# A change to a kernel

A Trainium2 kernel in raw Bass. Each change is traced through the code before it is run; then its result is given, and at the end why.

## The inputs

From the reference program:

~~~python
D_MODEL = 2048
BATCH = 1
SEQ = 256
DEPTH = 2
DEC_BATCH = 8
DEC_SEQ = 16
PAST_LEN = 128
CHUNK = 64
N_EVEN = (DEPTH + 1) // 2
N_ODD = DEPTH // 2
EPS = 1e-6
A_HEADS = 4
A_WIDTH = D_MODEL
A_HEAD_DIM = A_WIDTH // A_HEADS
GMLP_CHUNK = 128
B_HEADS = 8
B_DK = D_MODEL // B_HEADS
B_DV = D_MODEL // B_HEADS
B_WIDTH = B_HEADS * B_DV
ROPE_BASE = 10000.0
C_HEADS = 8
C_DK = D_MODEL // C_HEADS
C_DV = 2 * C_DK
C_WIDTH = C_HEADS * C_DV
GLA_RANK = 16
GLA_GATE_NORM = 16.0
GLA_BLOCK = 16
E_SPLITS = [A_WIDTH, A_WIDTH, A_WIDTH, B_HEADS * B_DK, B_HEADS * B_DK, B_WIDTH, B_WIDTH]
E_IN = sum(E_SPLITS)
E_MIX = A_WIDTH + B_WIDTH
O_SPLITS = [C_HEADS * C_DK, C_HEADS * C_DK, C_WIDTH, C_WIDTH, GLA_RANK]
O_IN = sum(O_SPLITS)
O_MIX = C_WIDTH
kernel_name = 'streaming_gmlp_retnet_gla_adaln'
_drawn_inputs = setup_inputs
def setup_inputs(seed: int = 0) -> dict:
    key = jax.random.key(seed)
    ks = jax.random.split(key, 24)
    f32 = jnp.float32
    nrm = lambda k, shape, s: jax.random.normal(k, shape, f32) * s
    return {
        'x_prompt': nrm(ks[0], (BATCH, SEQ, D_MODEL), 1.0),
        'x_sample': nrm(ks[1], (DEC_BATCH, DEC_SEQ, D_MODEL), 1.0),
        'state_ret': nrm(ks[2], (N_EVEN, DEC_BATCH, B_HEADS, B_DK, B_DV), B_DK ** -0.5),
        'state_gla': nrm(ks[3], (N_ODD, DEC_BATCH, C_HEADS, C_DK, C_DV), C_DK ** -0.5),
        'c_prompt': nrm(ks[4], (BATCH, D_MODEL), 1.0),
        'c_sample': nrm(ks[5], (DEC_BATCH, D_MODEL), 1.0),
        'norm_g': 1.0 + nrm(ks[6], (DEPTH, D_MODEL), 0.02),
        'w_mod': nrm(ks[7], (DEPTH, D_MODEL, 3 * D_MODEL), D_MODEL ** -0.5),
        'b_mod': nrm(ks[8], (DEPTH, 3 * D_MODEL), 0.02),
        'w_in_e': nrm(ks[9], (N_EVEN, D_MODEL, E_IN), D_MODEL ** -0.5),
        'gmlp_ln_g': 1.0 + nrm(ks[10], (N_EVEN, A_WIDTH), 0.02),
        'gmlp_ws': nrm(ks[11], (N_EVEN, A_HEADS, GMLP_CHUNK, GMLP_CHUNK), GMLP_CHUNK ** -0.5),
        'gmlp_bs': 1.0 + nrm(ks[12], (N_EVEN, A_HEADS, GMLP_CHUNK), 0.02),
        'ret_norm_g': 1.0 + nrm(ks[13], (N_EVEN, B_DV), 0.02),
        'w_out_e': nrm(ks[14], (N_EVEN, E_MIX, D_MODEL), E_MIX ** -0.5),
        'w_in_o': nrm(ks[15], (N_ODD, D_MODEL, O_IN), D_MODEL ** -0.5),
        'w_gk2': nrm(ks[16], (N_ODD, GLA_RANK, C_HEADS * C_DK), GLA_RANK ** -0.5),
        'b_gk': nrm(ks[17], (N_ODD, C_HEADS * C_DK), 0.02),
        'gla_norm_g': 1.0 + nrm(ks[18], (N_ODD, C_DV), 0.02),
        'w_out_o': nrm(ks[19], (N_ODD, O_MIX, D_MODEL), O_MIX ** -0.5),
        'final_g': 1.0 + nrm(ks[20], (D_MODEL,), 0.02),
    }
def setup_inputs(seed=0):
    import zlib
    import numpy as np
    out = dict(_drawn_inputs(seed))
    spreads = {}
    factors = {'gmlp_ln_g': 23.303,
     'gmlp_bs': 19.395,
     'ret_norm_g': 27.508,
     'b_gk': 4.852,
     'gla_norm_g': 100.645,
     'final_g': 23.025}
    for name, (base, spread) in spreads.items():
        noise = np.random.default_rng([zlib.crc32(name.encode()), seed]).standard_normal(out[name].shape)
        drawn = base * np.exp(spread * noise) if base else spread * noise
        out[name] = __import__('jax').numpy.asarray(drawn.astype(out[name].dtype))
    for name, factor in factors.items():
        out[name] = (out[name] * factor).astype(out[name].dtype)
    return out
~~~

## The kernel

This version passes the check below. Parts that the changes do not touch are left out, as marked.

~~~python
from contextlib import ExitStack
import numpy as np
import concourse.bass as bass
from concourse import mybir
from concourse.alu_op_type import AluOpType as ALU
F32 = mybir.dt.float32
F32R = mybir.dt.float32r
U8 = mybir.dt.uint8
ACT = mybir.ActivationFunctionType
P = 128
D = 2048
KT = D // P
NB = 8
LS = 16
NT = 3
NTOK = NT * P
SMP = 2 * P
W = 512
PAST = 128
A_HEADS, B_HEADS, C_HEADS = 4, 8, 8
DK = 256
DVB, DVC = 256, 512
KH = DK // P
RANK = 16
GATE = 1 / 16.0
EPS = 1e-6
NC9 = 1 + NB
# ... lines 28 to 35 left out
N_MOD = 24
PANEL = [(0, q // 2 + 4 * (q % 2)) for q in range(8)] + [
    (0, 8), (1, 0), (1, 1), (0, 9), (0, 10), (0, 11), (1, 8), (1, 9),
    (1, 2), (1, 3), (1, 4), (1, 5), (1, 6), (1, 7), (1, 10), (1, 11)]
GATES = [q for q in range(N_MOD) if PANEL[q][1] >= 8]
# ... lines 41 to 55 left out
YB = 8
# ... lines 57 to 60 left out
def build(nc, a, consts, outs):
    y_p, y_s, ret_p, ret_s, gla_p, gla_s, gmlp_v = outs
    gate_dram = nc.dram_tensor("gate_rows", [2, NC9, D], F32, kind="Internal").ap()
# ... lines 64 to 70 left out
    with ExitStack() as ctx:
        def sb(name, shape, dt=F32):
            return ctx.enter_context(nc.sbuf_tensor(name, shape, dt))
# ... lines 74 to 79 left out
        SC = bank("scores", [P, W])
        OB = [bank("mixed0", [P, W]), bank("mixed1", [P, W])]
        raw = [sb(f"raw{j}", [P, GK, W]) for j in range(NSLOT)]
        whi = [sb(f"whi{j}", [P, GK, W], F32R) for j in range(NSLOT)]
        wlo = [sb(f"wlo{j}", [P, GK, W], F32R) for j in range(NSLOT)]
        hT = [sb("hT_hi", [P, KT, NTOK], F32R), sb("hT_lo", [P, KT, NTOK], F32R)]
        yT = [sb("yT_hi", [P, YB, NTOK], F32R), sb("yT_lo", [P, YB, NTOK], F32R)]
        x = sb("x", [P, NT, D])
        ident = sb("ident", [P, P])
        sel = sb("sel", [P, NC9])
        modT = sb("modT", [P, 2 * KT, NC9])
        cT = sb("cT", [P, KT, CROW])
        small = sb("small", [P, 32])
        stats = sb("stats", [P, NT, 4, 6])
# ... lines 94 to 100 stand in the diff
        def carve(at, *shape):
            v = work[:, at:at + int(np.prod(shape))]
            if len(shape) == 2:
                v = v.rearrange("p (a b) -> p a b", a=shape[0])
            if len(shape) == 3:
# ... lines 106 to 120 stand in the diff
        va, ug, wz = carve(0, NT, W), carve(1536, NT, W), carve(3072, NT, W)
        ln_g = carve(4608, W)
        wsT = carve(9744, 2, P)
# ... lines 124 to 129 left out
        qkT = carve(3216, 2 * KH, NTOK)
# ... lines 131 to 134 left out
        kob = carve(8080, DK)
        pst = carve(8336, KH, DVB)
        C0 = 8980
        mask_u = carve(C0, P).bitcast(U8)
# ... lines 139 to 146 stand in the diff
        onc = carve(276, NT, W)
        bb = carve(1812, KH, NTOK)
        ktok = carve(1812, NT, DK)
        qd, kd = carve(2580, KH, NTOK), carve(3348, KH, NTOK)
        lev = [carve(4116, KH, 2 * P), carve(4628, KH, 2 * P)]
        pstc = carve(4116, KH, DVC)
        ee = carve(5140, KH, NTOK)
# ... lines 154 to 156 left out
        flat = [t[:, :, :].rearrange("p a b -> p (a b)")[:, 0:KT * RANK].rearrange("p (k c) -> p k c", k=KT) for t in yT]
# ... lines 158 to 160 left out
        out_g = {"gm": carve(6656, 2, W), "rt": carve(5776, 2, W), "last rt": carve(4752, 2, W), "gl": carve(7444, 2, W)}
        names = """passed hi_ready lo_ready w_used acc_full const_in ws_in bs_in x_in c_in ident_done
            cT_full th_done cT_done zero_done ws_zero ws_masked wsT_full wsT_done
            vrow_in vec_full vec_done gb_in gate_out mod_used modsb_done sel_full sel_done ms_done rstd_done diag_done
            xT_full h_prompt h_done hT_hi_done hT_done
# ... lines 166 to 172 stand in the diff
        acc_out = [sem(f"acc_out{t}") for t in range(NT)]
        main_in = [sem(f"main_in{k}") for k in range(2)]
        mod_in = [sem(f"mod_in{k}") for k in range(len(MT))]
        st_in = [sem(f"st_in{i}") for i in range(NST)]
        st_out = [sem(f"st_out{i}") for i in range(NST)]
        def at_least(eng, sm, n):
            if not isinstance(n, int) or n > 0:
                eng.wait_ge(sm, n)
# ... lines 181 to 189 left out
        def mod_bank(q):
            for ps in IN_HEAD:
                for p, qs in enumerate(ps):
                    if q in qs:
                        return (OB[0], OB[1], T[qs.index(q)])[p]
# ... lines 195 to 199 left out
        def up_bank(c, i):
            return (T, OB)[c % 2][i]
        def ret_up_bank(c, i):
            return (T, (OB[0], SC))[c % 2][i]
# ... lines 204 to 276 left out
        def _(sp):
# ... lines 278 to 292 left out
            def load_main(n, src):
                at_least(sp, s["lo_ready"], n - 1)
                sp.dma_start(raw[2 * (n % 2)][:, :, :], src).then_inc(main_in[n % 2], 16)
            def load_batch(q, b):
                layer, p = PANEL[q]
# ... lines 298 to 309 left out
            def start():
                sp.dma_start(crow[0:1, :], a["c_prompt"]).then_inc(s["c_in"], 16)
                sp.dma_start(crow[1:NC9, :], a["c_sample"]).then_inc(s["c_in"], 16)
# ... lines 313 to 336 left out
            def two_projections(w, c0, gap, h):
                def src(k):
# ... lines 339 to 354 left out
            def out(kind, pn, kb, r, ai, yi, oi, last, before, behind=False):
                layer = int(kind == "gl")
                for j in range(NSLOT):
                    load(r, j, wo[layer][:, bass.ds(kb + GK * j, GK), bass.ds(pn * W, W)])
            def finish():
# ... lines 360 to 367 left out
                sp.wait_ge(s["gate_out"], 16 * len(GATES))
# ... lines 369 to 374 left out
        def _(pool):
            def start():
# ... lines 377 to 379 left out
                pool.memset(ident[:, :], 0.0)
                pool.drain()
                pool.affine_select(out=ident[:, :], in_=ident[:, :], compare_op=ALU.not_equal, fill=1.0, base=0,
                                   pattern=[[-1, P]], channel_multiplier=1).then_inc(s["ident_done"], 1)
                pool.dma_start(sel[:, :], consts["sel"]).then_inc(s["const_in"], 16)
                pool.dma_start(vrow[0:96, :], b_m.rearrange("l (c p) -> (l c) p", p=P)).then_inc(s["vrow_in"], 16)
                pool.dma_start(vrow[96:P, :], a["norm_g"].rearrange("l (c p) -> (l c) p", p=P))\
# ... lines 387 to 403 left out
            def low(layer, k):
                pool.wait_ge(s["hT_hi_done"], layer * KT + k + 1)
                pool.tensor_tensor(hT[1][:, k, :], hf[k % 2], hT[0][:, k, :].bitcast(F32),
                                   ALU.subtract).then_inc(s["hT_done"], 1)
            def modulation():
                rsqrt(1)
                for k in range(KT):
                    low(0, k)
            def gate_bias(i):
# ... lines 413 to 426 stand in the diff
                for t in range(NT):
                    pool.wait_ge(acc_out[t], ai + LEAD)
                    pool.tensor_tensor(y[:, t, :], y[:, t, :], gate_tile(t), ALU.mult).then_inc(s["y_done"], 1)
            def gmlp(h, n0, ai, before):
                at_least(pool, s["va_done"], h * NT + LEAD)
# ... lines 432 to 451 left out
            def out(kind, pn, kb, r, ai, yi, oi, last, before, behind=False):
                layer = int(kind == "gl")
                def gate_rows(g):
                    pool.dma_start(g[:, 0, :], gate_dram[layer, 0, bass.ds(pn * W, W)].partition_broadcast(P))\
                        .then_inc(s["g_in"], 16)
                    pool.dma_start(g[:, 1, :], gate_dram[layer, 1:NC9, bass.ds(pn * W, W)]
                                   .rearrange("b (o n) -> b o n", o=1).to_broadcast([NB, LS, W]))\
                        .then_inc(s["g_in"], 16)
                gates = 3 if kind == "gm" and pn == 0 else 4 if layer == 0 else 8
                pool.wait_ge(s["gate_out"], 16 * gates)
# ... lines 462 to 469 left out
                for t in range(2 if last else NT):
                    pool.wait_ge(acc_out[t], ai + 1 + LEAD)
                    xs = x[:, t, bass.ds(pn * W, W)]
                    pool.tensor_tensor(xs, xs, out_tmp[kind][:, t, :], ALU.add).then_inc(s["x_added"], 1)
            def ret_setup():
                pool.wait_ge(s["x_added"], NT * O_RT + LEAD)
                pool.wait_ge(s["mix_done"], NT * A_HEADS + LEAD)
                for dst, src in ((cs, consts["cos"]), (sn, consts["sin"]), (mask01, consts["mask01"]),
                                 (hc_all, consts["hc"]), (ret_g, a["ret_norm_g"][0].partition_broadcast(P))):
                    pool.dma_start(dst, src).then_inc(s["rt_const"], 16)
                gate_store(IN_OUT[1][1])
                pool.wait_ge(s["gate_out"], 16 * len(GATES))
                for dst, src in ((smask, consts["scan_mask"]), (parity, consts["parity"]),
                                 (gla_g, a["gla_norm_g"][0].partition_broadcast(P))):
                    pool.dma_start(dst, src).then_inc(s["gl_const"], 16)
                pool.dma_start(wlr_raw, w_o[:, :, 12288:12288 + RANK]).then_inc(s["lrw_in"], 16)
# ... lines 486 to 504 left out
            def spread_q(q_samples):
                for b2 in range(2):
                    qv = q_samples.rearrange("p k (b c l) -> p k b c l", c=2, l=LS)[:, :, :, b2, :]
                    dst = qmask[:, :, :, :].rearrange("p k (b c) l -> p k b c l", c=2)[:, :, :, b2, LS * b2:LS * b2 + LS]
                    for kt in range(KH):
                        last = pool.tensor_copy(dst[:, kt], qv[:, kt])
                last.then_inc(s["qm_done"], 1)
            def ret(h, r, ai, oi, before, mid):
# ... lines 513 to 519 left out
                spread_q(qkT[:, 0:KH, SMP:NTOK])
# ... lines 521 to 529 left out
                if isinstance(h, int) and h == B_HEADS - 1:
                    pool.wait_ge(s["yb_full"], Y_RT + 2 * YB)
                    g = out_g["last rt"]
                    pool.dma_start(g[:, 0, :], gate_dram[0, 0, 0:W].partition_broadcast(P)).then_inc(s["g_in"], 16)
                    pool.dma_start(g[:, 1, :], gate_dram[0, 1:NC9, 0:W]
                                   .rearrange("b (o n) -> b o n", o=1).to_broadcast([NB, LS, W])).then_inc(s["g_in"], 16)
# ... lines 536 to 538 left out
            def gate_weights(h):
                pool.dma_start(gkw[0:RANK, :], a["w_gk2"][0, :, bass.ds(h * DK, DK)]).then_inc(s["gkw_in"], 16)
                pool.dma_start(gkw[RANK:RANK + 1, :], a["b_gk"][:, bass.ds(h * DK, DK)]).then_inc(s["gkw_in"], 16)
            def gla(h, r, ai, oi, before, mid, first):
# ... lines 543 to 549 stand in the diff
                    gate_weights(0)
                if mid:
                    mid()
                    ai = ai + 4
                pool.wait_ge(s["dec_done"], h * 5 + 1)
                apart(pool)
                spread_q(qd[:, :, SMP:NTOK])
                if not (isinstance(h, int) and h == C_HEADS - 1):
                    pool.wait_ge(s["gk_full"], h * KH + KH + LEAD)
# ... lines 559 to 580 left out
        def _(act):
            def split(r, j):
# ... lines 583 to 585 left out
                act.activation(whi[jj][:, :, :], raw[jj][:, :, :], ACT.Copy).then_inc(s["hi_ready"], 1)
# ... lines 587 to 589 left out
            def split_main(n):
# ... lines 591 to 596 left out
                act.activation(whi[n % NSLOT][:, :, :], main_raw(n), ACT.Copy).then_inc(s["hi_ready"], 1)
            def start():
# ... lines 599 to 602 left out
                act.activation(vecT, OB[0][:, 0:P], ACT.Copy).then_inc(s["vec_done"], 1)
            def panel_out(q):
                act.wait_ge(s["mod_used"], BATCH[q, NBATCH - 1] + 1)
                at_least(act, s["sel_full"], q)
                act.activation(modsb, mod_bank(q)[:, :], ACT.Copy).then_inc(s["modsb_done"], 1)
            def prompt(layer, k):
                act.wait_ge(s["xT_full"], layer * KT + k + 1)
                at_least(act, s["hT_done"], layer * KT + k - 1)
                act.activation(hf[k % 2][:, 0:SMP], XB[k % 2][:, 0:SMP], ACT.Identity,
                               scale=modT[:, KT + k, 0:1], bias=modT[:, k, 0:1]).then_inc(s["h_prompt"], 1)
            def high(layer, k):
                act.wait_ge(s["h_done"], layer * KT + k + 1)
                act.activation(hT[0][:, k, :], hf[k % 2], ACT.Copy).then_inc(s["hT_hi_done"], 1)
            def modulation():
                for m in range(8):
# ... lines 618 to 622 left out
                    if m % 2 == 0:
                        act.wait_ge(s["sel_done"], m)
# ... lines 625 to 627 left out
                        if m in (4, 6):
                            act.wait_ge(s["wsT_full"], m // 2 - 1)
                            act.activation(wsT_all[:, :, m // 2 - 2, :],
                                           OB[0][:, :].rearrange("p (h t) -> p h t", h=A_HEADS),
                                           ACT.Copy).then_inc(s["wsT_done"], 1)
# ... lines 633 to 638 left out
                act.wait_ge(s["sel_done"], 8)
# ... lines 640 to 645 left out
            def turned(before, q0, wide=False):
                kind, h, yi, yb = before
                for q in (q0, q0 + 1):
                    src = turn_bank(kind, q, wide)[:, 0:NTOK].rearrange("p (o n) -> p o n", o=1)
                    act.wait_ge(s["yb_full"], yi + (q + 1))
                    act.activation(yT[0][:, bass.ds(yb + q, 1), :],
                                   src, ACT.Copy, scale=0.5).then_inc(s["yb_hi"], 1)
# ... lines 653 to 704 left out
            def ret(h, r, ai, oi, before, mid):
# ... lines 706 to 712 left out
                for t in range(NT):
                    acc_ready(act, t, ai, r + 1)
                    act.activation(qkr[:, t, :], acc[:, t, :], ACT.Copy).then_inc(acc_out[t], 1)
# ... lines 716 to 725 left out
                for t in range(NT):
                    act.wait_ge(s["qkT_full"], h * NT + (t + 1))
                    if t == 0:
                        at_least(act, s["x_added"], oi * NT + LEAD)
                    act.activation(qkT[:, :, P * t:P * t + P], T[t % 2][:, :].rearrange("p (q n) -> p q n", q=4),
                                   ACT.Copy).then_inc(s["qkT_done"], 1)
# ... lines 732 to 734 left out
                for t in range(NT):
# ... lines 736 to 738 left out
                    act.activation(vb[:, t, :], acc[:, t, 0:DVB], ACT.Copy).then_inc(s["v_done"], 1)
                    act.activation(wb[:, t, :], acc[:, t, DVB:W], ACT.Tanh, scale=0.5).then_inc(s["z_tanh"], 1)
            def gla(h, r, ai, oi, before, mid, first):
                def gates():
                    for kt in range(KH):
                        act.wait_ge(s["gk_full"], h * KH + (kt + 1) + LEAD)
                        act.activation(ee[:, kt, :], OB[kt][:, 0:NTOK], ACT.Abs)
                    act.drain()
                    act.activation(ee, ee, ACT.Exp, scale=-1.0)
                    act.drain()
                    act.activation(ee, ee, ACT.Ln, bias=1.0).then_inc(s["gk_ln"], 1)
# ... lines 750 to 755 stand in the diff
                    split(r, 2)
                    if before:
                        turned(before, 0)
# ... lines 759 to 762 left out
                for t in range(NT):
                    acc_ready(act, t, ai, r + 1)
                    act.activation(vc[:, t, :], acc[:, t, :], ACT.Copy).then_inc(acc_out[t], 1)
                if first:
                    gates()
                def factors():
                    act.wait_ge(s["dif_done"], h * 2 + 1)
                    for sign, dst in ((GATE, qd), (-GATE, kd)):
                        act.activation(dst[:, :, 0:SMP], ee[:, :, 0:SMP], ACT.Exp, scale=sign)
                        last = act.activation(dst[:, :, SMP:NTOK], bb[:, :, SMP:NTOK], ACT.Exp, scale=sign)
                    last.then_inc(s["exp_done"], 1)
# ... lines 774 to 780 left out
                    act.activation(ee[:, :, SMP:NTOK], ee[:, :, SMP:NTOK], ACT.Exp, scale=-GATE)
                    act.activation(eb, bb[:, :, SMP:NTOK].rearrange("p k (b l) -> p k b l", l=LS)[:, :, :, LS - 1],
# ... lines 783 to 808 left out
                act.activation(ktok[:, 0:2, :], T[0][:, :].rearrange("p (t d) -> p t d", t=2), ACT.Copy)\
                   .then_inc(s["kt_done"], 1)
                act.wait_ge(s["kt_full"], h * 2 + 2)
                act.activation(ktok[:, 2, :], T[1][:, 0:DK], ACT.Copy, scale=parity[:, 0:1])
                act.activation(koc, T[1][:, 0:DK], ACT.Copy, scale=parity[:, 1:2]).then_inc(s["kt_done"], 1)
                split(r + 3, 2)
                split(r + 3, 3)
                for t in range(NT):
                    acc_ready(act, t, ai + 1, r + 3)
                    act.activation(vc[:, t, :], acc[:, t, :], ACT.Copy).then_inc(acc_out[t], 1)
                split(r + 4, 0)
                act.wait_ge(s["o_full"], h * 2 + (2 * B_HEADS + 1))
                for t in range(2):
                    act.activation(onc[:, t, :], OB[t][:, :], ACT.Copy).then_inc(s["op_done"], 1)
                for kt in range(KH):
                    act.wait_ge(s["pst_full"], h * KH + (B_HEADS + kt + 1))
                    act.activation(pstc[:, kt, :], T[kt][:, :], ACT.Copy).then_inc(s["pst_done"], 1)
                for j in range(1, NSLOT):
                    split(r + 4, j)
                splits(r + 5)
                for t in range(NT):
                    acc_ready(act, t, ai + 2, r + 5)
# ... lines 831 to 836 stand in the diff
                act.activation(wlr[0], wlr_raw, ACT.Copy).then_inc(s["lrw_hi"], 1)
                act.wait_ge(s["sel_done"], N_MOD)
                for g in range(KT // 2):
                    prompt(1, 2 * g)
                    prompt(1, 2 * g + 1)
                    high(1, 2 * g)
                    high(1, 2 * g + 1)
                    if g:
                        split(r + (g - 1) // NSLOT, (g - 1) % NSLOT)
# ... lines 846 to 852 stand in the diff
                v = lev[n % 2].rearrange("p k (n w) -> p k n w", w=w)
                for kt in range(KH):
                    act.activation(v[:, kt, :, 0:w // 2], v[:, kt, :, 0:w // 2], ACT.Exp, scale=-GATE)
                    last = act.activation(v[:, kt, :, w // 2:w], v[:, kt, :, w // 2:w], ACT.Exp, scale=GATE)
                last.then_inc(s["exp_done"], 1)
# ... lines 858 to 860 left out
        def _(dve):
            def split(r, j):
                jj, rr = (j + AHEAD) % NSLOT, r + (j + AHEAD) // NSLOT
                dve.wait_ge(s["hi_ready"], 4 * rr + (jj + 1))
                dve.tensor_tensor(wlo[jj][:, :, :], raw[jj][:, :, :], whi[jj][:, :, :].bitcast(F32),
                                  ALU.subtract).then_inc(s["lo_ready"], 1)
# ... lines 867 to 869 left out
            def split_main(n):
                j = n % NSLOT
                dve.wait_ge(s["hi_ready"], n + 1)
                dve.tensor_tensor(wlo[j][:, :, :], main_raw(n), whi[j][:, :, :].bitcast(F32),
                                  ALU.subtract).then_inc(s["lo_ready"], 1)
            def start():
# ... lines 876 to 878 left out
                dve.scalar_tensor_tensor(out=cTf, in0=cth, scalar=1.0,
                                         in1=SC[:, 0:KT * NC9].rearrange("p (k c) -> p k c", k=KT),
                                         op0=ALU.add, op1=ALU.mult)
                dve.drain()
                dve.tensor_scalar(cT[:, :, 0:NC9], cTf, 0.5, None, ALU.mult).then_inc(s["cT_done"], 1)
# ... lines 884 to 887 left out
            def norm(pieces, src, n, scale=None):
# ... lines 889 to 896 left out
                dve.tensor_scalar(ms, ms, EPS, None, ALU.add).then_inc(s["ms_done"], 1)
                dve.wait_ge(s["rstd_done"], n + 1)
            def aggregate(pieces, src):
                if src is not None:
                    for t in range(NT):
                        for q in range(pieces):
                            dve.bn_stats(stats[:, t, q, :], src(t, q))
# ... lines 904 to 907 left out
            def diagonals():
                for t in range(NT):
                    last = dve.tensor_scalar(diag[:, t, :], ident[:, :], rstd[:, t:t + 1], None, ALU.mult)
                last.then_inc(s["diag_done"], 1)
            def per_stream(k):
                return modT[:, k, 1:NC9].rearrange("p (b o) -> p b o", o=1).to_broadcast([P, NB, LS])
            def sample(layer, k):
                dve.wait_ge(s["h_prompt"], layer * KT + k + 1)
                hs = hf[k % 2][:, SMP:NTOK].rearrange("p (b l) -> p b l", b=NB)
                dve.tensor_tensor(hs, XB[k % 2][:, SMP:NTOK].rearrange("p (b l) -> p b l", b=NB),
                                  per_stream(KT + k), ALU.mult)
                dve.drain()
                dve.tensor_tensor(hs, hs, per_stream(k), ALU.add).then_inc(s["h_done"], 1)
            def vec(c):
                return vecT[:, c:c + 4].rearrange("p (c o) -> p c o", o=1).to_broadcast([P, 4, NC9])
            def selected(q, src):
                layer, p = PANEL[q]
                dve.wait_ge(s["sel_full"], q + 1)
# ... lines 926 to 933 stand in the diff
                                         vec(48 * layer + 4 * p), ALU.add)
                if p >= 4:
                    dve.drain()
                    last = dve.scalar_tensor_tensor(out=m, in0=m, scalar=1.0, in1=vec(96 + KT * layer + 4 * (p - 4)),
                                                    op0=ALU.add, op1=ALU.mult)
                last.then_inc(s["sel_done"], 1)
            def modulation():
# ... lines 941 to 950 left out
                for m in range(1, 8):
                    selected(m - 1, OB[0])
# ... lines 953 to 958 left out
                selected(7, OB[0])
# ... lines 960 to 963 left out
            def turned(before, q0, wide=False):
                kind, h, yi, yb = before
                for q in (q0, q0 + 1):
                    src = turn_bank(kind, q, wide)[:, 0:NTOK].rearrange("p (o n) -> p o n", o=1)
                    dve.wait_ge(s["yb_hi"], yi + (q + 1))
                    dve.scalar_tensor_tensor(out=yT[1][:, bass.ds(yb + q, 1), :],
                                             in0=src, scalar=0.5,
                                             in1=yT[0][:, bass.ds(yb + q, 1), :].bitcast(F32),
                                             op0=ALU.mult, op1=ALU.subtract).then_inc(s["yb_lo"], 1)
            def silu(z0, th, z):
                for t in range(NT):
                    dve.wait_ge(s["z_tanh"], z0 + (t + 1))
                    dve.scalar_tensor_tensor(out=th(t), in0=th(t), scalar=1.0, in1=z(t),
                                             op0=ALU.add, op1=ALU.mult).then_inc(acc_out[t], 1)
            def gmlp(h, n0, ai, before):
# ... lines 979 to 984 left out
                def norm_stats():
# ... lines 986 to 988 left out
                    dve.tensor_scalar(ms, mean_var[:, :, 1], EPS, None, ALU.add).then_inc(s["ms_done"], 1)
# ... lines 990 to 999 left out
                def mixed():
                    for t in range(NT):
                        dve.wait_ge(s["mix_full"], h * NT + (t + 1) + LEAD)
                        dve.wait_ge(acc_out[t], ai + 2 + LEAD)
                        dve.scalar_tensor_tensor(out=ug[:, t, :], in0=(OB[0], OB[1], SC)[t][:, :],
                                                 scalar=bs_cur[:, t // 2:t // 2 + 1], in1=ug[:, t, :],
                                                 op0=ALU.add, op1=ALU.mult).then_inc(s["mix_done"], 1)
# ... lines 1007 to 1069 left out
            def ret_update(before, c):
                for i in range(2):
                    dve.wait_ge(s["up_full"], before[1] * (2 * CH_RT) + (2 * c + i + 1))
                    half = state[c][:, W * i:W * i + W]
                    dve.scalar_tensor_tensor(out=half, in0=half, scalar=hc[:, HC_S:HC_S + 1], in1=ret_up_bank(c, i)[:, :],
                                             op0=ALU.mult, op1=ALU.add).then_inc(s["up_done"], 1)
# ... lines 1076 to 1091 left out
            def ret(h, r, ai, oi, before, mid):
# ... lines 1093 to 1112 left out
                for t in range(NT):
# ... lines 1114 to 1117 left out
                    sn_t = sn[:, t:t + 1, :].to_broadcast([P, 2, P])
# ... lines 1119 to 1122 left out
                    dve.tensor_tensor(v4, v4, cs[:, t:t + 1, :].to_broadcast([P, 4, P]), ALU.mult)
                    dve.drain()
                    o = qkr[:, t, :].rearrange("p (q e n) -> p q e n", q=2, e=2)
                    dve.tensor_tensor(o[:, :, 0, :], o[:, :, 0, :], sv[:, :, 0, :], ALU.subtract)
                    dve.tensor_tensor(o[:, :, 1, :], o[:, :, 1, :], sv[:, :, 1, :], ALU.add).then_inc(s["rot_done"], 1)
# ... lines 1128 to 1131 left out
                if before and not mid:
                    turned(before, 0)
                for j in range(1, NSLOT):
# ... lines 1135 to 1140 stand in the diff
                    dve.tensor_scalar(kt_, kt_, hc[:, HC_K + t:HC_K + t + 1], None, ALU.mult)
                dve.drain()
                dve.tensor_scalar(k2, k2, hc[:, HC_KE:HC_KE + 1], None, ALU.mult).then_inc(s["kd_done"], 1)
                splits(r + 3)
                dve.wait_ge(s["sc_full"], h + 1)
                for n, (c0, c1) in enumerate(((0, 256), (256, 384), (384, 512))):
                    last = dve.scalar_tensor_tensor(out=sTb[:, c0:c1], in0=SC[:, c0:c1],
                                                    scalar=hc[:, HC_PW + n:HC_PW + n + 1], in1=mask01[:, c0:c1],
                                                    op0=ALU.mult, op1=ALU.mult)
                last.then_inc(s["sT_done"], 1)
                silu(h * NT + Z_RT, lambda t: wb[:, t, :], lambda t: acc[:, t, DVB:W])
            def first_tiles(r):
                dve.wait_ge(s["x_added"], NT * O_GL + LEAD)
# ... lines 1154 to 1159 stand in the diff
                    sample(1, k)
                    if k % 2 and k >= 3:
# ... lines 1162 to 1169 stand in the diff
                b = bb[:, :, 0:SMP].rearrange("p k (n w) -> p k n w", w=w)
                for kt in range(KH):
                    last = dve.tensor_tensor(v[:, kt], b[:, kt],
                                             b[:, kt, :, w // 2 - 1:w // 2].to_broadcast([P, SMP // w, w]),
                                             ALU.subtract)
                return last
            def level_mult(n):
# ... lines 1177 to 1180 left out
                for kt in range(KH):
                    dve.tensor_tensor(v[:, kt, :, 0:w // 2], v[:, kt, :, 0:w // 2], k[:, kt, :, 0:w // 2], ALU.mult)
                    last = dve.tensor_tensor(v[:, kt, :, w // 2:w], v[:, kt, :, w // 2:w], q[:, kt, :, w // 2:w],
                                             ALU.mult)
                last.then_inc(s["dec_done"], 1)
            def gla(h, r, ai, oi, before, mid, first):
# ... lines 1187 to 1192 stand in the diff
                    if before:
                        turned(before, 0)
                    split(r, 3)
                    if before:
                        turned(before, 2)
                dve.wait_ge(s["gk_ln"], h + 1)
                for kt in range(KH):
                    dve.scalar_tensor_tensor(out=ee[:, kt, :], in0=OB[kt][:, 0:NTOK], scalar=0.0, in1=ee[:, kt, :],
                                             op0=ALU.min, op1=ALU.subtract).then_inc(s["gk_done"], 1)
                dve.drain()
                for kt in range(KH):
                    dve.tensor_tensor_scan(bb[:, kt, :], smask, ee[:, kt, :], 0.0, ALU.mult, ALU.add)
# ... lines 1205 to 1211 left out
                b16 = bb[:, :, SMP:NTOK].rearrange("p k (n w) -> p k n w", w=LS)
                e16 = ee[:, :, SMP:NTOK].rearrange("p k (n w) -> p k n w", w=LS)
                for kt in range(KH):
                    dve.tensor_tensor(e16[:, kt], b16[:, kt], b16[:, kt, :, LS - 1:LS].to_broadcast([P, NB, LS]),
                                      ALU.subtract)
                    last = dve.tensor_tensor(e32[:, kt], b32[:, kt], b32[:, kt, :, 15:16].to_broadcast([P, 8, 32]),
                                             ALU.subtract)
                last.then_inc(s["dif_done"], 1)
# ... lines 1220 to 1290 left out
        def _(pe):
            def mm(out, lhsT, rhs, start=True, stop=True):
                return pe.matmul(out, lhsT, rhs, start=start, stop=stop, skip_group_check=True)
# ... lines 1294 to 1311 left out
            def start():
# ... lines 1313 to 1319 left out
                pe.transpose(OB[0][:, 0:P], vrow, ident[:, :]).then_inc(s["vec_full"], 1)
# ... lines 1321 to 1337 left out
            def turn_x(layer, k):
                pe.wait_ge(s["diag_done"], layer + 1)
# ... lines 1340 to 1346 left out
            def modulation():
                pe.wait_ge(s["cT_done"], 1)
                pe.wait_ge(s["vec_done"], 1)
                for m in range(8):
                    k0 = 4 * (m // 2 - 1)
                    for b in range(NBATCH):
# ... lines 1353 to 1368 left out
                        if m in (4, 6) and b == 3:
                            pe.wait_ge(s["ws_masked"], 1)
                            pe.wait_ge(s["sel_done"], m)
# ... lines 1372 to 1402 left out
            def gmlp(h, n0, ai, before):
                def mix():
                    pe.wait_ge(s["va_done"], h * NT + NT + LEAD)
                    pe.wait_ge(s["sel_done"], IN_HEAD[h][1][0] + 1)
                    pe.wait_ge(s["wcur_done"], h + 1)
                    for t in range(NT):
                        mm((OB[0], OB[1], SC)[t][:, :], wsT[:, t // 2, :], va[:, t, :]).then_inc(s["mix_full"], 1)
# ... lines 1410 to 1429 left out
            def gm_out(ph, pn, n, ai, yi, oi, before):
                for g in range(NSLOT):
# ... lines 1432 to 1443 left out
                    if g % 2:
                        if g == 1 and pn == 0:
                            pe.wait_ge(s["sel_done"], IN_HEAD[2 * ph + 1][2][0] + 1)
# ... lines 1447 to 1470 left out
            def ret_setup():
                select(N_MOD - 1, SC)
                pe.wait_ge(s["sel_done"], N_MOD)
            def ret_prompt(before):
# ... lines 1475 to 1480 left out
                mm(OB[0][:, DVB:W], sTb[:, 2 * P:3 * P], vb[:, 1, :], False, True).then_inc(s["o_full"], 1)
# ... lines 1482 to 1514 left out
            def ret(h, r, ai, oi, before, mid):
# ... lines 1516 to 1542 left out
                def scores():
                    pe.wait_ge(s["qkT_done"], h * NT + NT)
                    at_least(pe, s["sT_done"], h + LEAD)
                    for k0, q0, n, c0 in ((0, 0, 256, 0), (128, 128, 128, 256), (256, 256, 128, 384)):
                        for kt in range(KH):
                            ins = mm(SC[:, c0:c0 + n], qkT[:, KH + kt, k0:k0 + P], qkT[:, kt, q0:q0 + n],
# ... lines 1549 to 1551 left out
            def first_projection(r, ai):
                pe.wait_ge(s["lrw_done"], 1)
                pe.wait_ge(s["o_done"], NT * B_HEADS + LEAD)
                def part(g):
                    pe.wait_ge(s["hT_done"], KT + GK * g + GK)
                    for k in (2 * g, 2 * g + 1):
                        for n, (hp, wp) in enumerate(((0, 0), (0, 1), (1, 0))):
                            ins = mm(OB[0][0:RANK, 0:NTOK], wlr[wp][:, k, :], hT[hp][:, k, :],
                                     k == 0 and n == 0, k == KT - 1 and n == 2)
                    if g == 7:
                        ins.then_inc(s["lrT_full"], 1)
                    granule(4 * r + g, g % NSLOT, hT, GK * g, g == 0, g == 7, ai)
                for k in range(KT):
                    turn_x(1, k)
                    if k % 2 and k >= 3:
                        part((k - 3) // 2)
                part(7)
# ... lines 1569 to 1578 stand in the diff
                    gates()
                else:
                    project(r, ai, {1: gates, **end_steps(before, 2)})
                if mid:
                    mid()
                    r, ai = r + 4, ai + 4
                def turn(t):
# ... lines 1586 to 1588 left out
                    for q in range(4):
                        ins = pe.transpose(T[t % 2][:, P * q:P * q + P], vc[:, t, P * q:P * q + P], ident[:, :])
# ... lines 1591 to 1594 left out
                def block_scores(key, query, k0, k1, q0, q1, c0):
                    row = k0 % P
                    for kt in range(KH):
                        ins = mm(SC[row:row + k1 - k0, c0:c0 + q1 - q0], key[:, kt, k0:k1], query[:, kt, q0:q1],
                                 kt == 0, kt == KH - 1)
                    return ins
                def diagonal():
# ... lines 1602 to 1606 left out
                    block_scores(kd, qd, SMP, NTOK, SMP, NTOK, 384)
# ... lines 1608 to 1635 left out
                def prompt():
# ... lines 1637 to 1642 left out
                    mm(OB[1][:, :], sTc[:, 2 * P:3 * P], vc[:, 1, :], False, True).then_inc(s["o_full"], 1)
# ... lines 1644 to 1726 left out
def kernel(**inputs):
# ... lines 1728 to 1731 left out
    def dram_in(name, array):
        array = np.ascontiguousarray(array)
        arrays[name] = array
        return nc.dram_tensor(name, array.shape, mybir.dt.from_np(array.dtype), kind="ExternalInput").ap()
# ... lines 1736 to 1741 left out
~~~

## The check

Each version is built for the chip and then run in the instruction-level simulator with its race detector on. The run must end, and the outputs must be finite and agree with the reference within bounds. A version can fail by a data race, a semaphore race, a deadlock, NaN or inf, wrong values, a read of memory that it has not written, or a refusal by the build. The simulator fills memory that was never written with NaN and refuses most reads of bytes that still belong to an earlier tile.

## Change 1, to the kernel above

~~~diff
--- before.py
+++ after.py
@@ -94,7 +94,8 @@
         cst = sb("cst", [P, 4])
         state = [sb(f"state{s}", [P, 1024]) for s in range(NST)]
         qmask = sb("qmask", [P, KH, NB, 32])
-        work = sb("work", [P, 10646])
+        work = sb("work", [P, 10262])
+        lr3 = sb("lr3", [P, NTOK], F32R)
         neg_half, zero = cst[:, 0:3], cst[:, 3:4]
         mean_var = small[:, 0:6].rearrange("p (t c) -> p t c", c=2)
         sq, ms, rstd, fac = small[:, 8:11], small[:, 12:15], small[:, 16:19], small[:, 20:23]
@@ -106,15 +107,15 @@
                 v = v.rearrange("p (a b c) -> p a b c", a=shape[0], b=shape[1])
             return v
         diag = carve(0, NT, P)
-        modsb, gb, gsb = carve(7680, W), carve(8192, W), carve(10004, W)
-        vrow, vecT = carve(5632, P), carve(10518, P)
+        modsb, gb = carve(7680, W), carve(8192, W)
+        vrow, vecT = carve(5632, P), carve(10006, P)
         XB = [SC, OB[1]]
         MT = [(raw[1][:, :, :], raw[3][:, :, :])] + [
             tuple(state[c][:, :].rearrange("p (k n) -> p k n", k=GK) for c in (2 * i, 2 * i + 1)) for i in range(2)] + [
             (carve(1536, GK, W), carve(3584, GK, W)), (carve(4608, GK, W), carve(5760, GK, W))]
         hf = [carve(2560 + NTOK * i, NTOK) for i in range(2)]
         crow = carve(3584, D)
-        cTf, cth = carve(10100, KT, NC9), carve(10244, KT, NC9)
+        cTf, cth = carve(2560, KT, NC9), carve(2720, KT, NC9)
         ws_nat, ws_diag = carve(512, A_HEADS, P), carve(1024, A_HEADS, P)
         wsT_all = carve(8704, A_HEADS, 2, P)
         bsT = carve(9728, 2, A_HEADS)
@@ -139,8 +140,8 @@
         smask = carve(C0 + 128, NTOK)
         gla_g = carve(C0 + 512, W)
         parity = carve(C0 + 1024, 2)
-        lrT = carve(C0 + 1026, NTOK)
-        wlr_raw, koc = carve(C0 + 1410, KT, RANK), carve(C0 + 1410, DK)
+        gk3 = yT[0][:, 4, 0:DK]
+        wlr_raw, koc = carve(C0 + 1026, KT, RANK), carve(C0 + 1026, DK)
         gkw = carve(0, DK)
         eb, bend = carve(256, KH, NB), carve(272, KH)
         qkTc = carve(276, 2 * KH, NTOK)
@@ -166,7 +167,7 @@
             ln_in wcur_done va_done va_out mix_full mix_done z_tanh y_done yb_full yb_hi yb_lo g_in x_added
             rt_const rot_done qkT_full qkT_done sc_full sT_done kd_done qm_done v_done o_full o_done
             pst_full pst_done pst_out up_full up_done
-            gl_const lrw_in lrw_hi lrw_done lrT_full ones_done lrT_done gkw_in gk_full gk_ln
+            gl_const lrw_in lrw_hi lrw_done lrT_full ones_done lrT_hi lrT_done gkw_in gkw_hi gkw_done gk_full gk_ln
             gk_done rp_done op_done dif_done exp_done dec_done lev_used kt_full kt_done fg_in final_done y_out""".split()
         s = {n: sem(n) for n in names}
         raw_in = [sem(f"raw_in{j}") for j in range(NSLOT)]
@@ -413,14 +414,14 @@
                 if i < len(GATES):
                     layer, p = PANEL[GATES[i]]
                     if i:
-                        pool.wait_ge(s["sel_done"], GATES[i - 1] + 1)
+                        pool.wait_ge(s["gate_out"], 16 * i)
                     pool.dma_start(gb[0:NC9, :], b_m[layer, p * W:p * W + W].partition_broadcast(NC9))\
                         .then_inc(s["gb_in"], 16)
             def gate_store(q):
                 if q in GATES:
                     layer, p = PANEL[q]
                     pool.wait_ge(s["sel_done"], q + 1)
-                    pool.dma_start(gate_dram[layer, :, (p - 8) * W:(p - 7) * W], gsb[0:NC9, :])\
+                    pool.dma_start(gate_dram[layer, :, (p - 8) * W:(p - 7) * W], gb[0:NC9, :])\
                         .then_inc(s["gate_out"], 16)
                     gate_bias(GATES.index(q) + 1)
             def products(ai, y, gate_tile):
@@ -543,7 +544,6 @@
                 for c in range(NST):
                     st_load(gla_piece, st_g, h, c, 2)
                 if first:
-                    pool.memset(lrT[0:32, :], 1.0).then_inc(s["ones_done"], 1)
                     rsqrt(2 + A_HEADS + B_HEADS)
                     for k in range(KT):
                         low(1, k)
@@ -750,6 +750,7 @@
                 if first:
                     first_tiles(r)
                 else:
+                    gate_high(h)
                     split(r, 0)
                     split(r, 1)
                     gates()
@@ -831,6 +832,11 @@
                     if t == 0:
                         act.wait_ge(s["y_done"], h * NT + Z_GL + LEAD)
                     act.activation(wc[t], acc[:, t, :], ACT.Tanh, scale=0.5).then_inc(s["z_tanh"], 1)
+            def gate_high(h):
+                act.wait_ge(s["gkw_in"], h * 32 + 32)
+                for p in (0, 32):
+                    last = act.activation(gk3[p:p + RANK + 1, :], gkw[0:RANK + 1, :], ACT.Copy)
+                last.then_inc(s["gkw_hi"], 1)
             def first_tiles(r):
                 act.wait_ge(s["x_added"], NT * O_GL + LEAD)
                 act.wait_ge(s["lrw_in"], 16)
@@ -846,7 +852,10 @@
                 split(r + 1, 3)
                 act.wait_ge(s["lrT_full"], 1)
                 act.wait_ge(s["ones_done"], 1)
-                act.activation(lrT[0:RANK, :], OB[0][0:RANK, 0:NTOK], ACT.Copy).then_inc(s["lrT_done"], 1)
+                for p in (0, 64):
+                    last = act.activation(lr3[p:p + RANK, :], OB[0][0:RANK, 0:NTOK], ACT.Copy)
+                last.then_inc(s["lrT_hi"], 1)
+                gate_high(0)
                 act.wait_ge(s["pst_out"], 16 * B_HEADS)
             def level_exp(n):
                 w = 64 << n
@@ -926,8 +935,7 @@
                 if p >= 8:
                     i = GATES.index(q)
                     dve.wait_ge(s["gb_in"], 16 * i + 16)
-                    at_least(dve, s["gate_out"], 16 * i)
-                    dve.tensor_tensor(gsb[0:NC9, :], src[0:NC9, :], gb[0:NC9, :], ALU.add).then_inc(s["sel_done"], 1)
+                    dve.tensor_tensor(gb[0:NC9, :], src[0:NC9, :], gb[0:NC9, :], ALU.add).then_inc(s["sel_done"], 1)
                     return
                 m = modT[:, 4 * p:4 * p + 4, :]
                 last = dve.tensor_tensor(m, src[:, 0:4 * NC9].rearrange("p (c n) -> p c n", c=4),
@@ -1135,6 +1143,8 @@
                     split(r + 2, j)
                 dve.wait_ge(s["qkT_full"], h * NT + NT)
                 k2 = qkr[:, 2, DK:2 * DK]
+                if isinstance(h, int) and h == 0:
+                    dve.wait_ge(s["gate_out"], 16 * len(GATES))
                 dve.tensor_scalar(kob, k2, hc[:, HC_KO:HC_KO + 1], None, ALU.mult)
                 for t in range(2):
                     kt_ = qkr[:, t, DK:2 * DK]
@@ -1154,6 +1164,9 @@
                 x_stats(3)
                 norm(4, None, 1 + A_HEADS + B_HEADS)
                 diagonals()
+                for p in (0, 32, 64):
+                    last = dve.tensor_copy(lr3[p:p + 32, :], ident[p:p + 32, (RANK, 0, 64 + RANK)[p // 32]:(RANK, 0, 64 + RANK)[p // 32] + 1].to_broadcast([32, NTOK]))
+                last.then_inc(s["ones_done"], 1)
                 dve.wait_ge(s["lrw_hi"], 1)
                 dve.tensor_tensor(wlr[1], wlr_raw, wlr[0].bitcast(F32), ALU.subtract).then_inc(s["lrw_done"], 1)
                 for k in range(KT):
@@ -1162,8 +1175,16 @@
                         split(r + (k - 3) // 2 // NSLOT, (k - 3) // 2 % NSLOT)
                 split(r + 1, 3)
                 dve.memset(sTc, 0.0)
+                dve.wait_ge(s["lrT_hi"], 1)
+                dve.tensor_tensor(lr3[32:32 + RANK, :], OB[0][0:RANK, 0:NTOK], lr3[0:RANK, :].bitcast(F32),
+                                  ALU.subtract).then_inc(s["lrT_done"], 1)
+                gate_low(0)
                 dve.wait_ge(s["gl_const"], 48)
                 dve.wait_ge(s["pst_out"], 16 * B_HEADS)
+            def gate_low(h):
+                dve.wait_ge(s["gkw_hi"], h + 1)
+                dve.tensor_tensor(gk3[64:64 + RANK + 1, :], gkw[0:RANK + 1, :], gk3[0:RANK + 1, :].bitcast(F32),
+                                  ALU.subtract).then_inc(s["gkw_done"], 1)
             def level_diff(n):
                 w = 64 << n
                 v = lev[n % 2].rearrange("p k (n w) -> p k n w", w=w)
@@ -1187,6 +1208,7 @@
                 if first:
                     first_tiles(r)
                 else:
+                    gate_low(h)
                     split(r, 0)
                     split(r, 1)
                     split(r, 2)
@@ -1569,10 +1591,10 @@
                 pe.wait_ge(s["lrT_done"], 1)
             def gla(h, r, ai, oi, before, mid, first):
                 def gates():
-                    pe.wait_ge(s["gkw_in"], h * 32 + 32)
+                    pe.wait_ge(s["gkw_done"], h + 1)
                     pe.wait_ge(s["up_done"], h * (2 * CH_GL) + 2 * N_RT)
                     for kt in range(KH):
-                        mm(OB[kt][:, 0:NTOK], gkw[0:RANK + 1, P * kt:P * kt + P], lrT[0:RANK + 1, :])\
+                        mm(OB[kt][:, 0:NTOK], gk3[0:65 + RANK, P * kt:P * kt + P], lr3[0:65 + RANK, :])\
                             .then_inc(s["gk_full"], 1)
                 if first:
                     first_projection(r, ai)
~~~

### Trace

1. Hunks in order.
 - `work` goes from 10646 to 10262 columns and `lr3` [128, 384] F32R is new.
 - `gsb` goes; `vecT` moves to 10006, `cTf`/`cth` to 2560/2720.
 - `lrT` goes; `gk3 = yT[0][:, 4, 0:DK]` is new; `wlr_raw`/`koc` move to 10006.
 - Semaphores `lrT_hi`, `gkw_hi`, `gkw_done` are added.
 - Pool: `gate_bias` waits on `gate_out`, the store reads `gb`, and the `lrT` memset goes.
 - ACT: `gate_high`, and two hi copies into `lr3`.
 - DVE: in-place `gb` add, `gate_out` wait before `kob` in head 0, `lr3` initialisation, lo subtractions, `gate_low`.
 - PE: the gate matmul has K = 81 on `gk3` and `lr3`, and waits on `gkw_done`.

2. Space. `work` loses 384 columns (1536 bytes) and `lr3` takes 384*4 = 1536 bytes. The sum does not change. Highest printed carves: `wlr_raw`, 10006 + 256 = 10262, exactly the new width; `vecT` ends at 10134. Nothing printed runs over.

3. `cTf` takes 2560..2704 and `cth` 2720..2864. GK is 2, since a state tile of 1024 is viewed as GK by 512. `MT[3]` is therefore 1536..2560 and 3584..4608, and `crow` is 3584..5632. `ws_diag` ends at 1536. The overlap is with `hf` (2560..3328), written by `prompt(0, k)`. Could that write come before the read of `cTf`? It needs modulation in `modT`, produced by DVE after `cT_done` and PE's wait on it. The order holds.

4. `vecT` at 10006..10134 lies past `wsT` (9744..10000) and past `parity` (10004..10006). `wlr_raw` covers it. Its DMA follows `pool.wait_ge(s["gate_out"], 16 * len(GATES))`. The last gate panel is q = 23, whose store follows `sel_done` 24, so every `vec()` read is over.

5. The `gb` cycle. i = 0: bias DMA, `gb_in` 16, DVE adds in place, `sel_done`, the store reads `gb`, then `gate_bias(1)` waits for `gate_out` 16 before overwriting. A middle trip, i = 4: wait 64, after four stores. Last, i = 7: wait 112; the following call is skipped by `i < len(GATES)`. Each store is complete before the refill, and only one is in flight, so a multiple of 16 has one meaning. DVE's removed `gate_out` wait is covered by `gb_in`. Pool waits only on a DMA it has already issued, so there is no cycle.

6. `gb` now lives longer, at 8192..8704. `kob` (8080..8336) and `pst` (8336..8848) overlap it. DVE waits for all of `gate_out` before `kob`. `pst` is written by ACT after prompt-state products; those need scaled keys, signalled by `kd_done` after the same wait. The PE lines of that chain are left out. The `rt_const` constants of `ret_setup` load while the bias of the last gate was already live in `gb`, so they could not have sat there before either. Does the new wait run if h is a loop variable? The guard needs an int; head 0's call is not printed. Its `before`/`mid` arguments differ from a steady head, which points to a peeled call, but this stays unseen. Can it hang? Pool issues that store right after the `rt_const` loads in `ret_setup`, once `sel_done` is 24; PE's `ret_setup` performs the final select before the heads.

7. Contents of `lr3`. For p = 0 the source is `ident[0:32, 16]`: one at row 16, else zero. For p = 32 it is column 0, all zero. For p = 64 it is column 80: one at row 80. ACT puts hi in rows 0..15 and 64..79; DVE puts lo in 32..47. The matmul over rows 0..80 gives hi*hi + lo*hi + hi*lo, bias hi through row 16, nothing through row 48, bias lo through row 80. This is the wanted gate with only lo*lo dropped.

8. Rows 17..31 and 49..63 of `gk3` are not written by `gate_high`. Are they NaN? `turned` wrote all 128 partitions of all eight blocks during the earlier phases, so slice 4 is finite, and `lr3` is zero there. The product is zero.

9. Operands. Starts are 0, 32 and 64 with 16, 17 or 32 partitions. `gate_low` reads two SBUF inputs, both from partition 0; the VectorE rule in the Trainium skill about two SBUF inputs starting in different quadrants is met. The lo subtraction of `lr3` has one PSUM and one SBUF input. The matmul output is 384 columns, inside a bank, and both operands are F32R.

10. Ordering in the first head. DVE `ones_done`, ACT waits, writes hi, `lrT_hi`; DVE waits and subtracts, `lrT_done`; PE waits on that before reusing `OB[0]`. ACT and DVE read `OB[0]` one after the other. PSUM bank collision between two readers, which the Trainium skill counts as an error too, is excluded by `lrT_hi`. A cycle? `lrT_full` needs part 7; DVE has passed `split(r + 1, 3)` before it waits on `lrT_hi`, so PE can get there. `wlr` lies in slice 0 of `yT`, disjoint from slice 4.

11. Later heads. `gate_high(h)` waits `gkw_in` 32h + 32; h = 1: 64, h = 7: 256. The load for h + 1 follows `gk_full` of head h, after PE waited `gkw_done`, after `gkw_hi`: both readers of `gkw` are finished. Pool issues it in the previous head, so no new cycle appears.

12. Does `gk3` hit live y data? A head fills four blocks. An odd head's y goes to slices 4..7 in the next head, and ACT runs `gates()` there (waiting `gk_full`) before `turned(before, 0)`. Head 2 thus reads `gk3` before slice 4 is overwritten by head 1's y. The output projection of that pair runs in head 2's `mid`; ACT then passes `acc_ready` for head 2's later projections, which PE executes after them. MATMULs complete in program order by the Trainium skill, so head 3's `gate_high` finds slice 4 free. The mapping of `yb` to heads is left out and inferred from YB = 8.

13. Weighing. No printed line gives a race, cycle or wrong term. The riskiest new access is `gk3` inside `yT[0]` slice 4, closed by ACT's `gk_full` wait before `turned`; next is `gb` living into retention head 0, closed by the added `gate_out` wait if that call is static. The forecast is a pass.

Verdict before the run: it passes the check (chance of passing: 80 in 100).

### Result

The version passed the check. It also gave the right result on a Trainium2 chip.

## Why change 1 passed

A near version failed with a data race:

~~~text
RaceCondition: Single-core race (core 0)
WRITE(work) without proper synchronization with prior op READ(work) that updates gate_out to 128, but this WRITE only waited on gate_out >= 112. The prior op is SDMA packets on SWDGE queue 0 (qPoolDynamic) engines 0,1,2,3,4,5,6,7,8 (#67 on engine 0).
Prior Instruction I-2909 :  PL DMACopy wait:S[sel_done]>=24 out=[dt.float32@gate_rows_set+19968:[[2048, 9], [1, 512]]] in=[dt.float32@work_set+8192:[[10262, 9], [1, 512]]] queue=qPoolDynamic mode=Copy oob_is_err=True cce_op=AluOpType.bypass single_packet=False ant_dge_precooked=False  update:S[gate_out]+=16
[cut]
~~~

From that version to this one:

~~~diff
--- before.py
+++ after.py
@@ -1144,4 +1144,6 @@
                 dve.wait_ge(s["qkT_full"], h * NT + NT)
                 k2 = qkr[:, 2, DK:2 * DK]
+                if isinstance(h, int) and h == 0:
+                    dve.wait_ge(s["gate_out"], 16 * len(GATES))
                 dve.tensor_scalar(kob, k2, hc[:, HC_KO:HC_KO + 1], None, ALU.mult)
                 for t in range(2):
~~~

The easiest place to break was `gb` at columns 8192 to 8704 of `work`. The final gate store now reads it directly: `pool.dma_start(gate_dram[layer, :, (p - 8) * W:(p - 7) * W], gb[0:NC9, :])`. In the unchanged kernel that store read `gsb` at 10004, which `kob` does not touch. `kob = carve(8080, DK)` ends at 8336, so its write shares 144 columns with `gb`.

`GATES` has eight entries. DVE's wait on `gb_in` carries only Pool's earlier `gate_out` wait of 16 * 7 = 112; the eighth store brings the semaphore to 128. The near version, without the DVE wait, failed on exactly that gap: a read of `work_set+8192` that "updates gate_out to 128", against a write that "only waited on gate_out >= 112". The message is cut before it names the writer; it is likely the `kob` `tensor_scalar` in head 0.

The added `dve.wait_ge(s["gate_out"], 16 * len(GATES))` stands before that instruction and closes it. The wait can be met: Pool issues the last store in `ret_setup` once `sel_done` is 24.

The deciding rule, that an overwrite by a compute engine must be ordered after the store's completion, here by a wait for its full increment, comes from the message. The Trainium skill's page on DMA agrees that only the full count shows completion. The version also gave the right result on a chip; the near version's chip behaviour is not run.

The trace in hindsight. The forecast was right. Step 6 decided it: it found `kob` and `pst` over the longer-lived `gb` and closed them with the added wait. Recounted: 8080 + 256 = 8336 and 8336 + 512 = 8848 both pass 8192. Step 6 left open whether head 0's call passes an int; since the near version differs only by the guarded wait and fails, the guard is taken in the passing build. Step 6 also rested on unprinted PE lines for `pst`. Step 12 inferred the map of `yb` to heads from `YB = 8`; the pass supports it for the simulated run.

To carry over. When a change drops a staging buffer so that a DMA store reads a buffer which later tiles overlap, check that the first overwrite waits for the last store's full count (here 128), and not merely for the count which the refill chain carried (112).
